# A change to a kernel

A Trainium2 kernel in Tile. Each change is traced through the code before it is run; then its result is given, and at the end why.

## The inputs

From the reference program:

~~~python
D_MODEL = 1024
BATCH = 1
SEQ = 256
DEPTH = 2
GRID_W = 64
EPS = 1e-6
Q_BLOCK = 128
ROPE_THETA = 10000.0
NEG_INF = -1e30
N_GROUPS = 4
GROUP_WIDTH = D_MODEL // N_GROUPS
MIX_WIDTH = N_GROUPS * GROUP_WIDTH
D_FF = 256 * ((8 * D_MODEL // 3 + 255) // 256)
NA_HEAD_DIM = 64
NA_HEADS = GROUP_WIDTH // NA_HEAD_DIM
NA_KH = 8
NA_KW = 16
MLA_HEADS = 4
MLA_V = GROUP_WIDTH // MLA_HEADS
MLA_NOPE = 64
MLA_ROPE = 32
MLA_Q_RANK = D_MODEL // 4
MLA_KV_RANK = D_MODEL // 8
DIFF_HEADS = 4
DIFF_V = GROUP_WIDTH // DIFF_HEADS
DIFF_QK = DIFF_V // 2
GQA_HEADS = 4
GQA_KV_HEADS = 2
GQA_DIM = GROUP_WIDTH // GQA_HEADS
T5_BUCKETS = 32
T5_MAX_DIST = 128
A_IN = 3 * NA_HEADS * NA_HEAD_DIM
B_IN = MLA_Q_RANK + MLA_KV_RANK + MLA_ROPE
C_IN = 3 * DIFF_HEADS * DIFF_V
D_IN = (GQA_HEADS + 2 * GQA_KV_HEADS) * GQA_DIM
IN_WIDTH = A_IN + B_IN + C_IN + D_IN
IN_SPLITS = [A_IN, A_IN + B_IN, A_IN + B_IN + C_IN]
DEPTH_2 = 1
HEAD_DIM = 64
RMS_EPS = 1e-6
NEG_INF_2 = -1e30
MOBA_TOPK = 3
def setup_inputs(seed=0):
    out = dict(first_inputs(seed))
    for name, value in second_inputs(seed + 1).items():
        if name != "x":
            out[name + "_2"] = value
    return out
def setup_inputs(seed=0):
    import zlib
    import numpy as np
    out = dict(_drawn_inputs(seed))
    spreads = {}
    factors = {'na_q_norm': 3.113,
     'na_k_norm': 3.04,
     'mla_q_lat_norm': 3.051,
     'mla_q_norm': 3.572,
     'mla_k_norm': 2.885,
     'diff_q_norm': 4.296,
     'diff_k_norm': 3.743,
     'gqa_q_norm': 3.563,
     'gqa_k_norm': 2.885,
     'ffn2_norm': 2.677,
     'pool_scale_2': 2.994,
     'sink_logits_2': 27.181}
    for name, (base, spread) in spreads.items():
        noise = np.random.default_rng([zlib.crc32(name.encode()), seed]).standard_normal(out[name].shape)
        drawn = base * np.exp(spread * noise) if base else spread * noise
        out[name] = __import__('jax').numpy.asarray(drawn.astype(out[name].dtype))
    for name, factor in factors.items():
        out[name] = (out[name] * factor).astype(out[name].dtype)
    return out
~~~

## The kernel

This version passes the check below. Parts that the changes do not touch are left out, as marked.

~~~python
import math
from contextlib import ExitStack
import numpy as np
import concourse.bass as bass
import concourse.tile as tile
from concourse import mybir
from concourse._compat import with_exitstack
F = mybir.dt.float32
R = mybir.dt.float32r
ACTF = mybir.ActivationFunctionType
ALU = mybir.AluOpType
AX = mybir.AxisListType
S = 256
D = 1024
# ... lines 15 to 49 left out
class Clock:
# ... lines 51 to 76 left out
    def ring(self, tag, bufs, ap):
        r = self.rings.setdefault(tag, [])
        r.append(ap.tensor.name)
        if len(r) > bufs:
            old = r[-1 - bufs]
            t = max((e[2] for b in (self.writes, self.reads) for e in b.pop(old, ())),
                    default=0.0)
            self._note(self.reads, ap, t, "dma")
# ... lines 85 to 98 left out
class Engine:
    def __init__(self, eng, name, clock, tc):
        self._eng, self._clock, self.name, self._tc = eng, clock, name, tc
    def __getattr__(self, op):
        f = getattr(self._eng, op)
        def call(*args, **kw):
# ... lines 105 to 110 left out
            sb = all(v.space != bass.MemoryType.PSUM for v in aps)
            if self.name == "act":
                cost = 55 + 0.84 * n + sum(93 for k in ("scale", "bias", "accum_out")
                                           if not isinstance(kw.get(k, 1.0), float))
            elif self.name == "dve":
# ... lines 116 to 125 left out
class Weights:
    UNIT = 1024
    def __init__(self, nc, act, dve, clock, stage, whi, wlo):
        self.nc, self.act, self.dve, self.clock = nc, act, dve, clock
# ... lines 130 to 133 left out
    def add(self, ap, k, n, per, cols=None):
        v = ap.rearrange("(k p) n -> p k n", p=128)
        if cols is not None:
# ... lines 137 to 139 left out
        for m in per if isinstance(per, list) else [per] * (k // per):
            assert m * n <= self.UNIT
            self.units.append((v[:, k0:k0 + m, :], m, n))
            k0 += m
        assert k0 == k
    def load(self):
        if self.units:
            src, per, n = self.units.pop(0)
            t = self.stage.tile([128, self.UNIT], F, tag="st", name="st")[:, :per * n]
            self.nc.sync.dma_start(out=t.rearrange("p (k n) -> p k n", n=n), in_=src)
            i = len(self.here) - N_STAGE
            at = max(self.here[-1:] + [self.cut_at[i] + 2000 if i >= 0 else 0.0]) + 1400
            self.here.append(at)
            self.clock.wrote(t, at)
            self.staged.append((t, n))
    def cut(self):
        if not self.staged:
            self.load()
        if self.staged:
            w, cols = self.staged.pop(0)
            m = w.shape[1]
            hi = self.whi.tile([128, self.UNIT], R, tag="hi", name="hi")[:, :m]
            lo = self.wlo.tile([128, self.UNIT], R, tag="lo", name="lo")[:, :m]
            self.clock.ring("hi", N_SPLIT, hi)
            self.clock.ring("lo", N_SPLIT, lo)
            self.act.activation(out=hi, in_=w, func=ACTF.Copy)
            n = len(self.cut_at)
            self.dve.tensor_tensor(out=lo, in0=w, in1=hi, op=ALU.subtract)
            self.cut_at.append(self.clock.t["dve"])
            self.ready.append(tuple(z.rearrange("p (k n) -> p k n", n=cols)
# ... lines 170 to 175 left out
    def get(self):
# ... lines 177 to 179 left out
        return (self.got - 1,) + self.ready.pop(0)
    def end(self, w):
        self.ended.add(w[0])
@with_exitstack
def decoder(ctx, tc, a, out):
    nc = tc.nc
    clock = Clock()
    act, dve, gps = (Engine(e, n, clock, tc) for e, n in (
        (nc.scalar, "act"), (nc.vector, "dve"), (nc.gpsimd, "pool")))
    PSUM = bass.MemoryType.PSUM
# ... lines 190 to 196 stand in the diff
    xt_p = pool("xt", 1)
    big = pool("big", 1)
    ws = Weights(nc, act, dve, clock, pool("stage", N_STAGE), whi_p, wlo_p)
    keep = pool("keep", 1)
    gain_p = pool("gain", 1)
    xg_p = pool("xg", 2)
    junk_p = pool("junk", 1)
    stat = pool("stat", 3)
    b1 = ctx.enter_context(ExitStack())
    wk = pool("wk", 2, b1)
# ... lines 207 to 233 left out
    for nm, n in IN2_ORDER:
        ws.add(a["w_in_2"], 8, n, 1024 // n, (IN2[nm], IN2[nm] + n))
    for c in range(0, 3 * D, 512):
        ws.add(a["w_in_2"], 8, 512, 2, (IN2["g"] + c, IN2["g"] + c + 512))
    for br in "cba":
        ws.add(a[f"w_proj_{br}_2"], 4, D, 1)
    ws.add(a["w_out_2"], 8, D, 1)
    x = keep.tile([128, 2, D], F, name="x")
# ... lines 242 to 247 stand in the diff
        return ap.rearrange("p (h d) -> p h d", d=d)
    def tok(t):
        return slice(t * 128, (t + 1) * 128)
    def half(h):
        return slice(h * 512, (h + 1) * 512)
    def psM():
        ps = mm_p.tile([128, 512], F, tag="mm", name="mmps")
        clock.ring("mm", 4, ps)
        return ps
    def psT():
# ... lines 258 to 266 stand in the diff
        nc.sync.dma_start(out=g, in_=ap.partition_broadcast(128))
        return g
    def mm(ps, lhsT, rhs, start, stop):
        clock.op("pe", _free(rhs) / 2.4 * (4 if rhs.dtype == F else 1) + 3, [ps], [lhsT, rhs])
        nc.tensor.matmul(ps, lhsT=lhsT, rhs=rhs, start=start, stop=stop)
    def T(ps, src):
        clock.op("pe", 110, [ps], [src])
        nc.tensor.transpose(ps, src, ident)
    def acc(pss, xh, xl, w, j, first, last):
        _, wh, wl = w
        for ps, c0, n in pss:
            mm(ps, xh, wh[:, j, c0:c0 + n], first, False)
            mm(ps, xh, wl[:, j, c0:c0 + n], False, False)
        for ps, c0, n in pss:
            mm(ps, xl, wh[:, j, c0:c0 + n], False, last)
    def rpow(ss, n, inv, tag):
        m = stat.tile([128, n], F, tag=f"m{tag}{n}", name="ms")
        dve.tensor_scalar(m, ss, inv, EPS, op0=ALU.mult, op1=ALU.add)
        r = stat.tile([128, n], F, tag=f"r{tag}{n}", name="r")
# ... lines 286 to 288 left out
        I = mybir.dt.int32
        dve.tensor_scalar(r.bitcast(I), m.bitcast(I), -0.5, float(0x5f3759df), op0=ALU.mult,
                          op1=ALU.add)
        q = stat.tile([128, 16], F, tag="q", name="q", bufs=1)[:, :n]
        for _ in range(3):
            dve.scalar_tensor_tensor(out=q, in0=m, scalar=-0.5, in1=r, op0=ALU.mult,
                                     op1=ALU.mult)
            dve.tensor_tensor(out=q, in0=q, in1=r, op=ALU.mult)
            dve.scalar_tensor_tensor(out=r, in0=q, scalar=1.5, in1=r, op0=ALU.add, op1=ALU.mult)
        return r
    def square_sum(src, tag):
        junk = junk_p.tile([128, D], mybir.dt.bfloat16, tag="junk", name="junk")
        ss = stat.tile([128, 1], F, tag="ss" + tag, name="ss")
        act.activation(out=junk[:, :src.shape[1]], in_=src, func=ACTF.Square, accum_out=ss)
        return ss
    def copy(i, out, in_):
        if i % 2:
            dve.tensor_copy(out, in_)
        else:
            act.activation(out=out, in_=in_, func=ACTF.Copy)
    def scaled(out, ps, s):
        act.activation(out=out, in_=ps, func=ACTF.Copy, scale=s)
    def less(lo, ps, s, hi):
        dve.scalar_tensor_tensor(out=lo, in0=ps, scalar=s, in1=hi.bitcast(F), op0=ALU.mult,
                                 op1=ALU.subtract)
    def split_out(hi, lo, ps, scale=None):
        if scale is None:
            act.activation(out=hi, in_=ps, func=ACTF.Copy)
            dve.tensor_tensor(out=lo, in0=ps, in1=hi, op=ALU.subtract)
        else:
            scaled(hi, ps, scale)
            less(lo, ps, scale, hi)
    def trans_split(hi, lo, src, scale=None):
        ps = psT()
        m = src.shape[1] // 128
        for j in range(m):
            T(ps[:, tok(j)], src[:, tok(j)])
        if scale is None or scale.shape[1] == 1:
            split_out(hi, lo, v3(ps[:, :128 * m], 128), scale)
        else:
            for j in range(m):
                scaled(hi[:, j], ps[:, tok(j)], scale[:, j:j + 1])
            for j in range(m):
                less(lo[:, j], ps[:, tok(j)], scale[:, j:j + 1], hi[:, j])
    bg = []
    def spawn(gen, first=False, at=None):
        at = clock.last if at is None else at
        bg.insert(0 if first else len(bg), [gen, at, at])
    def timed(f, *args):
        before, clock.last = clock.last, 0.0
        f(*args)
        end = clock.last
        clock.last = max(before, end)
        return end
    def resume(e):
        clock.last = e[2]
# ... lines 345 to 363 left out
        for _ in range(n):
# ... lines 365 to 368 left out
    def drain_until(cond):
        while not cond():
            if not run_ready():
                e = min((e for e in bg if not callable(e[1])), key=lambda e: e[1])
                clock.wait_pe(e[1])
# ... lines 374 to 377 left out
    class Norm:
# ... lines 379 to 390 left out
        def finish(self, t):
            r = rpow(square_sum(x[:, t, :], f"x{t}"), 1, 1.0 / D, f"x{t}")
            if self.final is not None:
                for h in range(2):
                    sl = x[:, t, half(h)]
                    dve.scalar_tensor_tensor(out=sl, in0=sl, scalar=r,
                                             in1=self.final[:, half(h)],
                                             op0=ALU.mult, op1=ALU.mult)
                r2 = rpow(square_sum(x[:, t, :], "f"), 1, 1.0 / D, "f")
                dve.tensor_tensor(out=r, in0=r, in1=r2, op=ALU.mult)
            rstd[t] = r
    def proj(K, n, per, evac, skew=False):
        ps = [psM() for _ in range(2)]
        per = per if isinstance(per, list) else [per] * (K // per)
        block = len(per) if skew else 1
        k0 = 0
        for u0 in range(0, len(per), block):
            w = [get() for _ in range(block)]
# ... lines 409 to 424 left out
    def wide(order, hi, lo, blocks, evac, before=None):
        nk = len(order)
        pss = [[psM() for _ in range(2)] for _ in range(2)]
        i0 = 0
        for b in blocks:
            w = [get() for _ in range(b)]
            last = i0 + b == nk
            for t in range(2):
                for hs in ((0,), (1,)) if last else ((0, 1),):
                    for i in range(i0, i0 + b):
# ... lines 435 to 437 left out
                        acc([(pss[t][h], h * 512, 512) for h in hs], hi[:, k, tok(t)],
                            lo[:, k, tok(t)], w[i - i0], 0, i == 0, i == nk - 1)
                        if t == 1 and hs[-1] == 1:
                            ws.end(w[i - i0])
                        if i < nk - 1:
                            tick()
                    if last:
                        evac(t, hs[0], pss[t][hs[0]])
            i0 += b
    def ffn(norm_out, first=None):
        hTh = big.tile([128, KF, S], R, tag="bigA", name="hTh")
        hTl = big.tile([128, KF, S], R, tag="bigB", name="hTl")
        for c in range(6):
            n = min(512, DFF - 512 * c)
            g = {}
            def ev_gate(t, ps):
                g[t] = wk.tile([128, 512], F, tag=f"fg{t}", name="fg", bufs=1)
                act.activation(out=g[t][:, :n], in_=ps[:, :n], func=ACTF.Silu, scale=rstd[t])
            def ev_up(t, ps):
                h = wk.tile([128, 512], F, tag=f"fh{t}", name="fh", bufs=1)
                dve.scalar_tensor_tensor(out=h[:, :n], in0=ps[:, :n], scalar=rstd[t],
                                         in1=g[t][:, :n], op0=ALU.mult, op1=ALU.mult)
                ks = slice(4 * c, 4 * c + n // 128)
                spawn(step(trans_split, hTh[:, ks, tok(t)], hTl[:, ks, tok(t)], h[:, :n]), True)
            proj(8, n, first if first and c == 0 else 1024 // n, ev_gate, skew=c == 0)
            proj(8, n, 1024 // n, ev_up)
# ... lines 464 to 560 stand in the diff
        att["busy"] = True
        while i4 < n:
            now = clock.pe
            nxt = [now + 300]
            if i4 < i3:
                nxt.append(y_at[i4])
            if i3 < i2:
                nxt.append(p_at[i3])
            if i2 < i1:
# ... lines 570 to 577 stand in the diff
            elif i3 < i2 and p_at[i3] <= now and i3 == i4 and have_v():
                y_at[i3] = timed(values, i3)
# ... lines 580 to 593 stand in the diff
                    scored()
                yield 0
            else:
                yield max(now + 100, min(nxt))
    def mixers(l, cols, rows, nlam, norm_out):
        yT = big.tile([128, 2, 11, S], R, tag="bigA", name="yT")
        yTh, yTl = yT[:, 0], yT[:, 1]
        scratch = big.tile([128, KF * S], F, tag="bigB", name="scratch")
        bias = scratch[:, 0:4096].rearrange("p (t h k) -> p t h k", t=2, h=8)
# ... lines 603 to 606 left out
        for i, src in enumerate((a["t5b"], a["nab"][l])):
            for t in range(2):
                nc.sync.dma_start(out=bias[:, t, 4 * i:4 * i + 4, :],
                                  in_=src[:, tok(t), :].rearrange("h q k -> q h k"))
# ... lines 611 to 615 left out
        def square(src):
            sq = scratch[:, 4864:4864 + _free(src)]
            if len(src.shape) == 3:
                sq = heads(sq, src.shape[2])
            act.activation(out=sq, in_=src, func=ACTF.Square)
            return sq
        def head_rstd(u, h, d, tag):
            ss = stat.tile([128, h], F, tag=f"hss{h}", name="hss")
            dve.reduce_sum(out=ss, in_=heads(square(u), d), axis=AX.X)
            return rpow(ss, h, 1.0 / d, tag)
        def by_head(out, in_, r, h, d):
            dve.tensor_tensor(out=out, in0=in_, in1=r[:, :h, None].to_broadcast([128, h, d]),
                              op=ALU.mult)
        def new_y():
            return wk.tile([128, 2, 256], F, tag="y", name="y")
        def new_yn(t):
            return wk.tile([128, 256], F, tag="yn", name="yn", bufs=1)
        def new_v(nh):
            return wk.tile([128, 2, nh, 64], F, tag="v", name="v", bufs=3)
        def new_qk(i):
            if i % 2 == 0:
                return tuple(v3(xg_p.tile([128, D], F, tag="xg", name="qkT"), 256)
                             for _ in range(2))
            return tuple(wk.tile([128, 4, 256], F, tag=n, name=n, bufs=1) for n in ("qT", "kT"))
        def post_rms(y, beta, k0):
            def post(t):
# ... lines 642 to 646 left out
                dve.scalar_tensor_tensor(out=yn, in0=y[:, t, :], scalar=r, in1=row(beta),
                                         op0=ALU.mult, op1=ALU.mult)
# ... lines 649 to 652 left out
            return post
        def ev_u(u):
            return lambda t, ps: scaled(u[:, t, :], ps, rstd[t])
        def ev_v(v):
            return lambda t, ps: scaled(v[:, t, :, 0:64], heads(ps[:, :256]), rstd[t])
        def pair(z, j):
            return z[:, j].bitcast(R), z[:, j + 2].bitcast(R)
        def qk_transposed(u, new, colq, colk, scale, hd, free=None):
            qcol = stat.tile([128, 1], F, tag="qcol", name="qcol")
            dve.scalar_tensor_tensor(out=qcol, in0=col(colq), scalar=scale, in1=col(colk),
                                     op0=ALU.mult, op1=ALU.mult)
            nh = 512 // hd
            rs = []
            for t in range(2):
                rs.append(head_rstd(u[:, t, :], nh, hd, "h"))
                yield 0
            yield
            for t in range(2):
                uh = heads(u[:, t, :], hd)
                by_head(uh, uh, rs[t], nh, hd)
# ... lines 673 to 676 left out
            qT, kT = new()
# ... lines 678 to 689 left out
        def latent(um, w):
# ... lines 691 to 702 left out
            rq, rk, ssr, cg, qs, ks, rs, kds = ({} for _ in range(8))
            for t in range(2):
# ... lines 705 to 708 left out
                cg[t] = wk.tile([128, 384], F, tag="pr", name="cg")
                dve.tensor_tensor(out=cg[t], in0=u[:, :384], in1=row("lat"), op=ALU.mult)
# ... lines 711 to 718 left out
            for t in range(2):
# ... lines 720 to 723 left out
                q = qs[t] = heads(wk.tile([128, 512], F, tag=f"fh{t}", name="qe",
                                          bufs=1)[:, :384], 96)
                scaled(q, heads(ps[:, :384], 96), rq[t])
# ... lines 727 to 729 left out
                kv = heads(ps, 128)
                k = ks[t] = heads(wk.tile([128, 384], F, tag="pr", name="ke"), 96)
# ... lines 732 to 737 left out
            for t in range(2):
                u = um[t]
                ss = stat.tile([128, 8], F, tag="hss8", name="hss")
                dve.reduce_sum(out=ss[:, 0:4], in_=square(qs[t]), axis=AX.X)
                dve.reduce_sum(out=ss[:, 4:8], in_=square(ks[t][:, :, 0:64]), axis=AX.X)
                dve.tensor_scalar(ss[:, 4:8], ss[:, 4:8], ssr[t], None, op0=ALU.add)
                kr = stat.tile([128, 32], F, tag="kr", name="kr", bufs=2)
                kd = kds[t] = stat.tile([128, 32], F, tag="kd", name="kd", bufs=2)
                for o in (0, 16):
                    dve.tensor_tensor(out=kd[:, o:o + 16], in0=u[:, 400 - o:416 - o],
                                      in1=mB[:, t, 1, o:o + 16], op=ALU.mult)
                dve.tensor_tensor(out=kr, in0=u[:, 384:416], in1=mA[:, t, 1], op=ALU.mult)
                dve.tensor_tensor(out=kd, in0=kd, in1=kr, op=ALU.add)
                rs[t] = rpow(ss, 8, 1.0 / 96, "hm")
# ... lines 752 to 754 left out
            for t in range(2):
                q, k, r = qs[t], ks[t], rs[t]
                by_head(q, q, r, 4, 96)
                by_head(k[:, :, 0:64], k[:, :, 0:64], r[:, 4:8], 4, 64)
                by_head(k[:, :, 64:96], kds[t][:, None, :].to_broadcast([128, 4, 32]),
                        r[:, 4:8], 4, 32)
                qr = q[:, :, 64:96]
                tm = heads(scratch[:, 5376 + 128 * t:5504 + 128 * t], 32)
                for o in (0, 16):
                    dve.tensor_tensor(
                        out=tm[:, :, o:o + 16], in0=qr[:, :, 16 - o:32 - o],
                        in1=mB[:, t, 0, o:o + 16][:, None, :].to_broadcast([128, 4, 16]),
                        op=ALU.mult)
                dve.tensor_tensor(out=qr, in0=qr,
                                  in1=mA[:, t, 0][:, None, :].to_broadcast([128, 4, 32]),
                                  op=ALU.mult)
# ... lines 771 to 773 left out
            qT, kT = new_qk(1)
            for t in range(2):
                for src, dst in ((qs[t], qT), (ks[t], kT)):
                    ps = v3(psT(), 128)
                    for h in range(4):
                        T(ps[:96, h, :], src[:, h, :])
                    if dst is qT:
                        scaled(dst[:96, :, tok(t)], ps[:96], qcol[:96])
                    else:
                        copy(t, dst[:96, :, tok(t)], ps[:96])
                    yield 0
# ... lines 785 to 797 stand in the diff
            qT, kT = yield from qk_transposed(u, lambda: new_qk(0), "diff_q", "diff_k",
                                              32 ** -0.5, 32)
            gcol = stat.tile([128, 1], F, tag="gcol", name="gcol")
            dve.tensor_scalar(gcol, col("subln"), 1.0 - lambda_init(l), None, op0=ALU.mult)
            def post(t):
                r = head_rstd(y[:, t, :], 4, 64, "hy")
                yield
                yield lambda: "yn" not in held
                held.add("yn")
                yn = new_yn(t)
                by_head(heads(yn), heads(y[:, t, :]), r, 4, 64)
                yield
                trans_split(yTh[:, 4:6, tok(t)], yTl[:, 4:6, tok(t)], yn, gcol)
                held.discard("yn")
# ... lines 812 to 825 stand in the diff
            qT, kT = yield from qk_transposed(u, lambda: new_qk(0), "na_q", "na_k",
                                              64 ** -0.5, 64, lambda: "diff_s" in finished)
            yield lambda: (4, 1) in finished
# ... lines 829 to 841 stand in the diff
            u = [w[:, 0:384] for w in ug]
            v = [heads(w[:, 384:512]) for w in ug]
            g = row("gqa")
            for t in range(2):
                for z, s in ((0, 0.125), (1, 1.0)):
                    for tab, c0, g0 in ((gA, 64, 128 * z), (gB, 128, 128 * z + 64)):
                        dve.scalar_tensor_tensor(
                            out=tab[:, t, z], in0=cst[:, t, c0:c0 + 64], scalar=s,
                            in1=g[:, g0:g0 + 64], op0=ALU.mult, op1=ALU.mult)
            rs, prs = [], []
            for t in range(2):
                rs.append(head_rstd(u[t], 6, 64, "h"))
                yield 0
            yield
            for t in range(2):
                u6 = heads(u[t])
                by_head(u6, u6, rs[t], 6, 64)
                pr = heads(wk.tile([128, 384], F, tag="gpr", name="pr"))
                tm = heads(wk.tile([128, 384], F, tag="prt", name="prt", bufs=1))
                for z, (h0, h1) in enumerate(((0, 4), (4, 6))):
                    n = h1 - h0
                    us, ts = (w[:, h0:h1, :].rearrange("p h (c e i) -> p h c e i", c=2, e=2)
                              for w in (u6, tm))
                    bs = gB[:, t, z].rearrange("p (c e i) -> p c e i", c=2, e=2)
                    for e in range(2):
                        for c in range(2):
                            dve.tensor_tensor(
                                out=ts[:, :, c, e, :], in0=us[:, :, c, 1 - e, :],
                                in1=bs[:, c, e, :][:, None, :].to_broadcast([128, n, 16]),
                                op=ALU.mult)
                    dve.tensor_tensor(
                        out=u6[:, h0:h1, :], in0=u6[:, h0:h1, :],
                        in1=gA[:, t, z][:, None, :].to_broadcast([128, n, 64]), op=ALU.mult)
                sh = "p (s hp) d -> p s hp d"
                dve.tensor_tensor(
                    out=pr[:, 0:4, :].rearrange("p (hp s) d -> p s hp d", s=2),
# ... lines 878 to 881 left out
                prs.append(pr)
                yield 0
            yield lambda: "mla_s" in finished
            qT, kT = new_qk(1)
            for t in range(2):
                pr = prs[t]
                ps = psT()
                for j in range(3):
                    T(ps[:, tok(j)], pr[:, 2 * j:2 * j + 2, :].rearrange("p h d -> p (h d)"))
                p3 = v3(ps, 128)
                split_out(qT[:, 0:2, tok(t)].bitcast(R), qT[:, 2:4, tok(t)].bitcast(R), p3[:, 0:2])
                split_out(kT[:, 0, tok(t)].bitcast(R), kT[:, 2, tok(t)].bitcast(R), p3[:, 2])
                yield 0
            yield
            yield lambda: (2, 1) in finished
# ... lines 897 to 910 stand in the diff
        spawn(differential(ud, vd), at=proj(8, 512, 2, ev_u(ud), skew=True))
        um = [wk.tile([128, 512], F, tag=f"fg{t}", name="um", bufs=1)[:, :416] for t in range(2)]
        w = []
        spawn(latent(um, w),
              at=proj(8, 416, 2, lambda t, ps: scaled(um[t], ps[:, :416], rstd[t])))
        proj(8, 256, 4, ev_v(vd))
        finished.add("diff_v")
        w += [get(), get()]
        un = wk.tile([128, 2, 512], F, tag="u", name="u")
        vn = new_v(4)
        spawn(neighbourhood(un, vn), at=proj(8, 512, 2, ev_u(un)))
# ... lines 922 to 924 left out
        def ev_gqa(t, ps):
            if not ug:
                drain_until(lambda: "mla_um" in finished)
                ug.extend(wk.tile([128, 512], F, tag=f"fg{i}", name="ug", bufs=1)
                          for i in range(2))
            scaled(ug[t], ps, rstd[t])
        at = proj(8, 512, 2, ev_gqa)
        spawn(grouped(ug), at=at)
# ... lines 933 to 945 left out
    warm = psT()
    for _ in range(WARM):
        mm(warm[:, 0:128], zero, zero, True, True)
# ... lines 949 to 951 left out
    spawn(step(nrm.half, 1, 0), at=0)
    spawn(step(nrm.half, 1, 1), at=0)
    spawn(step(nrm.finish, 0), at=0)
    spawn(step(nrm.finish, 1), at=0)
    for l in range(L):
        ffn(Norm(gains[:, 3 * l + 1]), FIRST if l == 0 else None)
        if l == 0:
            nc.sync.dma_start(out=cst, in_=a["cst"].rearrange("(t p) c -> p t c", p=128))
            for n in (3, 6):
                dve.tensor_tensor(out=gains[:, n], in0=gains[:, n], in1=gains[:, 7 + n // 6],
                                  op=ALU.mult)
        rows = sc.tile([128, NROWS], F, tag="rows", name="rows")
        nc.sync.dma_start(out=rows, in_=a["rows"][l].partition_broadcast(128))
        cols = stat.tile([128, NCOLS], F, tag="cols", name="cols", bufs=2)
# ... lines 966 to 968 left out
        lp = stat.tile([128, 2, 32], F, tag="lp", name="lp", bufs=1)
        dve.tensor_tensor(out=lp, in0=lr[:, :, 0, :], in1=lr[:, :, 1, :], op=ALU.mult)
        ls = stat.tile([128, 2], F, tag="ls", name="ls", bufs=1)
        dve.reduce_sum(out=ls, in_=lp, axis=AX.X)
        act.activation(out=ls, in_=ls, func=ACTF.Exp)
        nlam = stat.tile([128, 1], F, tag="nlam", name="nlam", bufs=2)
        dve.tensor_tensor(out=nlam, in0=ls[:, 1:2], in1=ls[:, 0:1], op=ALU.subtract)
        dve.tensor_scalar(nlam, nlam, -lambda_init(l), None, op0=ALU.add)
        mixers(l, cols, rows, nlam, Norm(gains[:, 3 * l + 2]))
        ffn(Norm(gains[:, 3 * l + 3], load_gain(a["final_norm"][l])))
    b1.close()
    one = pool("one", 1)
    wk = pool("wk2", 2)
# ... lines 982 to 994 left out
    nsink = one.tile([128, 8], F, name="nsink")
    nc.sync.dma_start(out=nsink, in_=a["sink_logits_2"].partition_broadcast(128))
    dve.tensor_scalar(nsink, nsink, -1.0, None, op0=ALU.mult)
    r8 = one.tile([128, 2], F, name="r8")
    vm = one.tile([128, 2, 8, 64], F, name="vm")
    vs = one.tile([128, 2, 2, 64], F, name="vs")
    fin2 = set()
    def mask(i, n):
        return masks[:, i:i + n, :].rearrange("p a b -> p (a b)")
    def new_qk():
        return tuple(one.tile([128, 4, S], F, tag=n, name=n) for n in ("qT", "kT"))
    def ev_to(dst, c0=0):
        return lambda t, ps: scaled(dst[:, t, c0:c0 + 512], ps, rstd[t])
    def ev_cq(t, ps):
        dve.tensor_scalar(r8[:, t:t + 1], rstd[t], 0.125, None, op0=ALU.mult)
        scaled(um[:, t, 0:512], ps, r8[:, t:t + 1])
    def ev_bq(t, ps):
        scaled(ub[:, t, 0:512].rearrange("p (hp s d) -> p s hp d", s=2, d=64),
               ps.rearrange("p (s hp d) -> p s hp d", s=2, d=64), r8[:, t:t + 1])
    def ev_bkv(t, ps):
        scaled(ub[:, t, 512:640], ps[:, 0:128], rstd[t])
        scaled(vs[:, t], heads(ps[:, 128:256]), rstd[t])
    yc, yb = (wk.tile([128, 2, 512], F, tag="y", name="y") for _ in range(2))
    ya = one.tile([128, 2, 512], F, name="ya")
    def done(what):
        def post(t):
# ... lines 1021 to 1023 left out
        return post
    def moba():
        qT, kT = new_qk()
        for t in range(2):
            for i, dst in enumerate((qT, kT)):
                ps = psT()
                for j in range(4):
                    T(ps[:, tok(j)], um[:, t, 512 * i + 128 * j:512 * i + 128 * j + 128])
                copy(i, dst[:, :, tok(t)], v3(ps, 128))
                yield 0
# ... lines 1034 to 1046 stand in the diff
        qT, kT = new_qk()
        for t in range(2):
            ps = psT()
            for j in range(4):
                T(ps[:, tok(j)], ub[:, t, tok(j)])
            copy(0, qT[:, :, tok(t)], v3(ps, 128))
            yield 0
            ps = psT()
            T(ps[:, :128], ub[:, t, 512:640])
            copy(1, kT[:, 0, tok(t)], ps[:, :128])
            yield 0
        fin2.add("swa_T")
# ... lines 1059 to 1072 stand in the diff
        for t in range(2):
            ps = psT()
            for g in range(4):
                for k in range(t + 1):
                    mm(ps[:, tok(g)], ua[:, k, tok(g)], band[:, t + k, g, :], k == 0, k == t)
            copy(t, pT[t], v3(ps, 128))
            yield 0
        yield
        for t in range(2):
            ps = psT()
            for g in range(4):
                mm(ps[:, tok(g)], pT[t][:, g, :], pw[:, g, :], True, True)
            dve.tensor_tensor(out=ya[:, t, :], in0=ps, in1=psc, op=ALU.mult)
            yield 0
        fin2.add("pool")
    def silus():
        yield lambda: "z" in fin2 and (1, 1) in fin2
        for i in (2, 1, 0):
            act.activation(out=z[i], in_=z[i], func=ACTF.Silu)
            fin2.add(("z", i))
            yield
    def gated(br, y):
# ... lines 1095 to 1097 left out
        for t in range(2):
            dve.tensor_tensor(out=y[:, t, :], in0=y[:, t, :], in1=z[br][:, t, :], op=ALU.mult)
# ... lines 1100 to 1107 left out
    spawn(moba(), at=proj(8, 512, 2, lambda t, ps: scaled(vm[:, t], heads(ps), rstd[t])))
    proj(8, 512, 2, ev_bq)
    spawn(swa(), at=proj(8, 256, 4, ev_bkv))
    spawn(pooling(), at=proj(8, 512, 2, ev_to(ua)))
# ... lines 1112 to 1118 left out
    for br, y in ((2, yc), (1, yb), (0, ya)):
# ... lines 1120 to 1124 left out
    for i in (2, 1, 0):
        act.activation(out=gates[i], in_=gates[i], func=ACTF.Sigmoid)
    mTh = xt_p.tile([128, 8, S], R, tag="xTh", name="mTh")
    mTl = xt_p.tile([128, 8, S], R, tag="xTl", name="mTl")
    def merge(br):
        def evac(t, h, ps):
            g, m = gates[br][:, t, half(h)], merged[:, t, half(h)]
            dve.tensor_tensor(out=g, in0=ps, in1=g, op=ALU.mult)
# ... lines 1133 to 1144 left out
    def last(t, h, ps):
# ... lines 1146 to 1150 left out
        dve.tensor_tensor(out=xg[t][:, half(h)], in0=sl, in1=gf[:, half(h)], op=ALU.mult)
# ... lines 1152 to 1264 left out
~~~

## The check

Each version is built for the chip and then run in the instruction-level simulator with its race detector on. The run must end, and the outputs must be finite and agree with the reference within bounds. A version can fail by a data race, a semaphore race, a deadlock, NaN or inf, wrong values, a read of memory that it has not written, or a refusal by the build. The simulator fills memory that was never written with NaN and refuses most reads of bytes that still belong to an earlier tile. Tile gives a tile its slot at its first write; tiles of one tag take their slots in the order in which the code first writes them, while other ready work may be reordered; a deadlock over slots is found when the kernel is built.

## Change 1, to the kernel above

~~~diff
--- before.py
+++ after.py
@@ -190,7 +190,7 @@
     def pool(name, bufs, stack=ctx, **kw):
         return stack.enter_context(tc.tile_pool(name=name, bufs=bufs, **kw))
     mm_p = pool("mm", 4, space=PSUM)
-    s_p = [pool(f"s{i}", 1, space=PSUM) for i in range(2)]
+    s_p = pool("s", 1, space=PSUM)
     t_p = pool("tp", 2, space=PSUM)
     const = pool("const", 1)
     whi_p, wlo_p = pool("whi", N_SPLIT), pool("wlo", N_SPLIT)
@@ -242,6 +242,8 @@
     xTh = xt_p.tile([128, 8, S], R, tag="xTh", name="xTh")
     xTl = xt_p.tile([128, 8, S], R, tag="xTl", name="xTl")
     rstd = {}
+    def by_pair(ap):
+        return ap.rearrange("p (a b d) -> p a b d", b=2, d=64)
     def v3(ap, n):
         return ap.rearrange("p (k n) -> p k n", n=n)
     def heads(ap, d=64):
@@ -258,9 +260,9 @@
         ps = t_p.tile([128, 512], F, tag="t", name="tps")
         clock.ring("t", 2, ps)
         return ps
-    def psS(i):
-        ps = s_p[i].tile([128, 256], F, tag="s", name="sps")
-        clock.ring(f"s{i}", 1, ps)
+    def psS():
+        ps = s_p.tile([128, 2, 2, 256], F, tag="s", name="sps")
+        clock.ring("s", 1, ps)
         return ps
     def load_gain(ap):
         g = gain_p.tile([128, D], F, tag="g", name="gain")
@@ -464,97 +466,113 @@
         wide(range(KF), hTh, hTl, [1] * (KF - 4) + [4],
              lambda t, h, ps: norm_out.update(t, h, ps, 0.5), lambda k, t: k < KF - 2 or not bg)
     att = {"busy": False, "pt": 0}
-    def softmax_pv(jobs, post, scored=None, have_v=lambda: True):
-        n = len(jobs)
-        diff = "nlam" in jobs[0]
-        ns = 1 if diff else 2
-        E, PT, YT, yts = {}, {}, {}, {}
+    def softmax_pv(groups, post, scored=None, have_v=lambda: True):
+        n = len(groups)
+        diff = "nlam" in groups[0]
+        E, PT, YT = {}, {}, {}
+        def two(ap):
+            return ap.rearrange("p (a b) -> p a b", b=2)
         def scores(i):
-            jb = jobs[i]
-            w = jb["nk"] * 128
-            ps = [psS(s) for s in range(2)]
-            e = E[i] = wk.tile([128, 2, 256], F, tag="E", name="E")
-            for s in range(2):
-                q, k = jb["qk"][s]
-                if not isinstance(q, tuple):
-                    mm(ps[s][:, :w], q, k, True, True)
-                    continue
-                mm(ps[s][:, :w], q[0], k[0], True, False)
-                mm(ps[s][:, :w], q[0], k[1], False, False)
-                mm(ps[s][:, :w], q[1], k[0], False, True)
-            nm = stat.tile([128, 2], F, tag="nm", name="nm")
-            if jb["bias"] is not None:
-                mx = stat.tile([128, 2], F, tag="mx", name="mx")
+            g = groups[i]
+            w = g["nk"] * 128
+            ps = psS()
+            es = E[i] = [wk.tile([128, 2, 256], F, tag="E", name="E") for _ in range(2)]
+            for p in range(2):
                 for s in range(2):
-                    dve.tensor_tensor_reduce(
-                        out=e[:, s, :w], in0=ps[s][:, :w], in1=jb["bias"][s], scale=1.0,
-                        scalar=-3e38, op0=ALU.add, op1=ALU.max, accum_out=mx[:, s:s + 1])
-                dve.tensor_scalar(nm, mx, -1.0, None, op0=ALU.mult)
-                src = [e[:, s, :w] for s in range(2)]
+                    q, k = g["qk"][p][s]
+                    o = ps[:, s, p, :w]
+                    if not isinstance(q, tuple):
+                        mm(o, q, k, True, True)
+                        continue
+                    mm(o, q[0], k[0], True, False)
+                    mm(o, q[0], k[1], False, False)
+                    mm(o, q[1], k[0], False, True)
+            nm = stat.tile([128, 4], F, tag="nm", name="nm")
+            if g["bias"] is not None:
+                mx = stat.tile([128, 4], F, tag="mx", name="mx")
+                for p in range(2):
+                    for s in range(2):
+                        dve.tensor_tensor_reduce(
+                            out=es[p][:, s, :w], in0=ps[:, s, p, :w], in1=g["bias"][p][s],
+                            scale=1.0, scalar=-3e38, op0=ALU.add, op1=ALU.max,
+                            accum_out=mx[:, 2 * p + s:2 * p + s + 1])
+                    dve.tensor_scalar(nm[:, 2 * p:2 * p + 2], mx[:, 2 * p:2 * p + 2], -1.0, None,
+                                      op0=ALU.mult)
             else:
-                src = [ps[s][:, :w] for s in range(2)]
                 for s in range(2):
-                    dve.tensor_reduce(out=nm[:, s:s + 1], in_=src[s], axis=AX.X, op=ALU.max,
-                                      negate=True)
-            if "nsink" in jb:
-                dve.tensor_tensor(out=nm, in0=nm, in1=jb["nsink"], op=ALU.min)
-                es = stat.tile([128, 2], F, tag="es", name="es")
-                dve.tensor_tensor(out=es, in0=nm, in1=jb["nsink"], op=ALU.subtract)
-                act.activation(out=es, in_=es, func=ACTF.Exp)
-            sm = stat.tile([128, 2], F, tag="sm", name="sm")
-            for s in range(2):
-                act.activation(out=e[:, s, :w], in_=src[s], func=ACTF.Exp, bias=nm[:, s:s + 1],
-                               accum_out=sm[:, s:s + 1])
-            if "nsink" in jb:
-                dve.tensor_tensor(out=sm, in0=sm, in1=es, op=ALU.add)
-            rs = jb["rs"] = stat.tile([128, 2], F, tag="rs", name="rs", bufs=6)
+                    dve.tensor_reduce(out=two(nm)[:, :, s], in_=ps[:, s, :, :w], axis=AX.X,
+                                      op=ALU.max, negate=True)
+            if "nsink" in g:
+                dve.tensor_tensor(out=two(nm), in0=two(nm), in1=g["nsink"], op=ALU.min)
+                ex = stat.tile([128, 4], F, tag="es", name="es")
+                dve.tensor_tensor(out=two(ex), in0=two(nm), in1=g["nsink"], op=ALU.subtract)
+                act.activation(out=ex, in_=ex, func=ACTF.Exp)
+            sm = stat.tile([128, 4], F, tag="sm", name="sm")
+            for p in range(2):
+                for s in range(2):
+                    e, c = es[p][:, s, :w], 2 * p + s
+                    act.activation(out=e, in_=e if g["bias"] is not None else ps[:, s, p, :w],
+                                   func=ACTF.Exp, bias=nm[:, c:c + 1], accum_out=sm[:, c:c + 1])
+            if "nsink" in g:
+                dve.tensor_tensor(out=sm, in0=sm, in1=ex, op=ALU.add)
+            rs = g["rs"] = stat.tile([128, 4], F, tag="rs", name="rs", bufs=6)
             dve.reciprocal(out=rs, in_=sm)
             if diff:
-                cf = stat.tile([128, 1], F, tag="cf", name="cf")
-                dve.scalar_tensor_tensor(out=cf, in0=sm[:, 0:1], scalar=jb["nlam"],
-                                         in1=rs[:, 1:2], op0=ALU.mult, op1=ALU.mult)
-                dve.scalar_tensor_tensor(out=e[:, 0, :], in0=e[:, 1, :], scalar=cf,
-                                         in1=e[:, 0, :], op0=ALU.mult, op1=ALU.add)
+                cf = stat.tile([128, 2], F, tag="cf", name="cf")
+                dve.scalar_tensor_tensor(out=cf, in0=two(sm)[:, :, 0], scalar=g["nlam"],
+                                         in1=two(rs)[:, :, 1], op0=ALU.mult, op1=ALU.mult)
+                for p in range(2):
+                    dve.scalar_tensor_tensor(out=es[p][:, 0, :], in0=es[p][:, 1, :],
+                                             scalar=cf[:, p:p + 1], in1=es[p][:, 0, :],
+                                             op0=ALU.mult, op1=ALU.add)
         def transposes(i):
-            nk = jobs[i]["nk"]
-            ps = psT().rearrange("p (s k q) -> p s k q", s=2, k=2)
-            PT[i] = wk.tile([128, 2, 2, 128], F, tag="PT", name="PT")
-            for s in range(ns):
-                for k in range(nk):
-                    T(ps[:, s, k, :], E[i][:, s, tok(k)])
-            copy(0, PT[i][:, :ns, :nk, :], ps[:, :ns, :nk, :])
+            nk = groups[i]["nk"]
+            PT[i] = []
+            if diff:
+                ps = psT().rearrange("p (s k q) -> p s k q", s=2, k=2)
+                pt = wk.tile([128, 2, 2, 128], F, tag="PT", name="PT")
+                for p in range(2):
+                    for k in range(nk):
+                        T(ps[:, p, k, :], E[i][p][:, 0, tok(k)])
+                copy(0, pt, ps)
+                PT[i] = [pt]
+            else:
+                for p in range(2):
+                    ps = psT().rearrange("p (s k q) -> p s k q", s=2, k=2)
+                    pt = wk.tile([128, 2, 2, 128], F, tag="PT", name="PT")
+                    for s in range(2):
+                        for k in range(nk):
+                            T(ps[:, s, k, :], E[i][p][:, s, tok(k)])
+                    copy(p, pt[:, :, :nk, :], ps[:, :, :nk, :])
+                    PT[i].append(pt)
             del E[i]
         def values(i):
-            jb = jobs[i]
-            ps = psT()[:, :128]
-            for s in range(ns):
-                r = slice(64 * s, 64 * s + 64)
-                for k in range(jb["nk"]):
-                    mm(ps[r, :], jb["v"][s][k], PT[i][:, s, k, :], k == 0, k == jb["nk"] - 1)
-            if diff and i % 2 == 0:
-                yts[0] = wk.tile([128, 128], F, tag="yt", name="yt")
-            elif not diff:
-                yts[0] = wk.tile([128, 128], F, tag="yt", name="yt")
-            yt = YT[i] = yts[0]
-            if diff:
-                r = slice(64 * (i % 2), 64 * (i % 2) + 64)
-                copy(0, yt[r, :], ps[0:64, :])
-            else:
-                copy(0, yt, ps)
+            g = groups[i]
+            w = 128 if diff else 256
+            ps = psT()[:, :w]
+            for p, pt in enumerate(PT[i]):
+                for s in range(2):
+                    v = g["v"][s] if diff else g["v"][p][s]
+                    for k in range(g["nk"]):
+                        mm(ps[64 * s:64 * s + 64, tok(p)], v[k], pt[:, s, k, :], k == 0,
+                           k == g["nk"] - 1)
+            yt = YT[i] = wk.tile([128, 256], F, tag="yt", name="yt", bufs=1)[:, :w]
+            copy(0, yt, ps)
             del PT[i]
         def finish(i):
-            if diff and i % 2 == 0:
-                return
-            ps = psT()[:, :128]
-            T(ps, YT[i])
+            g, yt = groups[i], YT.pop(i)
+            w = yt.shape[1]
+            ps = psT()[:, :w]
+            for p in range(w // 128):
+                T(ps[:, tok(p)], yt[:, tok(p)])
             if diff:
-                for j in (i - 1, i):
-                    dve.tensor_scalar(jobs[j]["y"], ps[:, 64 * (j % 2):64 * (j % 2) + 64],
-                                      jobs[j]["rs"][:, 0:1], None, op0=ALU.mult)
+                dve.tensor_tensor(out=g["y"], in0=heads(ps),
+                                  in1=two(g["rs"])[:, :, 0:1].to_broadcast([128, 2, 64]),
+                                  op=ALU.mult)
             else:
-                dve.tensor_tensor(out=jobs[i]["y"], in0=heads(ps),
-                                  in1=jobs[i]["rs"][:, :, None].to_broadcast([128, 2, 64]),
-                                  op=ALU.mult)
+                dve.tensor_tensor(
+                    out=g["y"], in0=ps.rearrange("p (a b d) -> p a b d", a=2, b=2),
+                    in1=two(g["rs"])[:, :, :, None].to_broadcast([128, 2, 2, 64]), op=ALU.mult)
         i1 = i2 = i3 = i4 = 0
         e_at, p_at, y_at = {}, {}, {}
         yield lambda: not att["busy"]
@@ -570,8 +588,8 @@
                 nxt.append(e_at[i2])
             if i4 < i3 and y_at[i4] <= now:
                 end = timed(finish, i4)
-                t = jobs[i4]["t"]
-                if post and (i4 == n - 1 or jobs[i4 + 1]["t"] != t):
+                t = groups[i4]["t"]
+                if post and (i4 == n - 1 or groups[i4 + 1]["t"] != t):
                     spawn(post(t), True, end)
                 i4 += 1
                 yield 0
@@ -580,14 +598,14 @@
                 att["pt"] -= 1
                 i3 += 1
                 yield 0
-            elif i2 < i1 and att["pt"] < 2 and e_at[i2] <= now:
+            elif i2 < i1 and att["pt"] < 1 and e_at[i2] <= now:
                 p_at[i2] = timed(transposes, i2)
                 att["pt"] += 1
                 i2 += 1
                 if i2 == n:
                     att["busy"] = False
                 yield 0
-            elif i1 < n and i1 - i2 < 2 and (i1 == 0 or e_at[i1 - 1] <= now + 300):
+            elif i1 < n and i1 == i2:
                 e_at[i1] = timed(scores, i1)
                 i1 += 1
                 if i1 == n and scored:
@@ -785,13 +803,13 @@
             yield
             jobs = []
             for t in range(2):
-                for p in range(2):
-                    hs = (2 * p, 2 * p + 1)
-                    jobs.append(dict(
-                        t=t, nk=2, bias=None,
-                        qk=[(qT[:96, h, tok(t)], kT[:96, h, :]) for h in hs],
-                        v=[[v[:, k, h, 0:64] for k in range(2)] for h in hs],
-                        y=heads(y[:, t, tok(p)])))
+                jobs.append(dict(
+                    t=t, nk=2, bias=None,
+                    qk=[[(qT[:96, 2 * p + s, tok(t)], kT[:96, 2 * p + s, :]) for s in range(2)]
+                        for p in range(2)],
+                    v=[[[v[:, k, 2 * p + s, 0:64] for k in range(2)] for s in range(2)]
+                       for p in range(2)],
+                    y=by_pair(y[:, t, :])))
             yield from softmax_pv(jobs, post_rms(y, "mla_beta", 2), lambda: finished.add("mla_s"))
         def differential(u, v):
             y = new_y()
@@ -812,14 +830,16 @@
                 finished.add((4, t))
             jobs = []
             for t in range(2):
-                for h in range(4):
-                    rs = [slice(64 * (h % 2) + 32 * m, 64 * (h % 2) + 32 * m + 32)
-                          for m in range(2)]
+                for j in range(2):
+                    rs = [[slice(64 * p + 32 * m, 64 * p + 32 * m + 32) for m in range(2)]
+                          for p in range(2)]
                     jobs.append(dict(
-                        t=t, nk=2, bias=[bias[:, t, h, :]] * 2, nlam=nlam,
-                        qk=[(pair(qT[r, :, tok(t)], h // 2), pair(kT[r], h // 2)) for r in rs],
-                        v=[[v[:, k, h, 0:64] for k in range(2)]],
-                        y=y[:, t, 64 * h:64 * h + 64]))
+                        t=t, nk=2, bias=[[bias[:, t, 2 * j + p, :]] * 2 for p in range(2)],
+                        nlam=nlam,
+                        qk=[[(pair(qT[r, :, tok(t)], j), pair(kT[r], j)) for r in rs[p]]
+                            for p in range(2)],
+                        v=[[v[:, k, 2 * j + p, 0:64] for k in range(2)] for p in range(2)],
+                        y=heads(y[:, t, tok(j)])))
             yield from softmax_pv(jobs, post, lambda: finished.add("diff_s"),
                                   lambda: "diff_v" in finished)
         def neighbourhood(u, v):
@@ -829,13 +849,15 @@
             y = new_y()
             jobs = []
             for t in range(2):
-                for p in range(2):
-                    jobs.append(dict(
-                        t=t, nk=2, bias=[bias[:, t, 4 + 2 * p + s, :] for s in range(2)],
-                        qk=[(pair(qT[64 * s:64 * s + 64, :, tok(t)], p),
-                             pair(kT[64 * s:64 * s + 64], p)) for s in range(2)],
-                        v=[[v[:, k, 2 * p + s, 0:64] for k in range(2)] for s in range(2)],
-                        y=heads(y[:, t, tok(p)])))
+                jobs.append(dict(
+                    t=t, nk=2, bias=[[bias[:, t, 4 + 2 * p + s, :] for s in range(2)]
+                                     for p in range(2)],
+                    qk=[[(pair(qT[64 * s:64 * s + 64, :, tok(t)], p),
+                          pair(kT[64 * s:64 * s + 64], p)) for s in range(2)]
+                        for p in range(2)],
+                    v=[[[v[:, k, 2 * p + s, 0:64] for k in range(2)] for s in range(2)]
+                       for p in range(2)],
+                    y=by_pair(y[:, t, :])))
             yield from softmax_pv(jobs, post_rms(y, "na_beta", 0),
                                   have_v=lambda: "na_v" in finished)
         def grouped(ug):
@@ -897,14 +919,13 @@
             y = new_y()
             jobs = []
             for t in range(2):
-                for hp in range(2):
-                    jobs.append(dict(
-                        t=t, nk=2, bias=None,
-                        qk=[(pair(qT[64 * s:64 * s + 64, :, tok(t)], hp),
-                             pair(kT[64 * s:64 * s + 64], 0))
-                            for s in range(2)],
-                        v=[[v[k][:, s, :] for k in range(2)] for s in range(2)],
-                        y=y[:, t, :].rearrange("p (s hp d) -> p s hp d", s=2, d=64)[:, :, hp, :]))
+                jobs.append(dict(
+                    t=t, nk=2, bias=None,
+                    qk=[[(pair(qT[64 * s:64 * s + 64, :, tok(t)], hp),
+                          pair(kT[64 * s:64 * s + 64], 0)) for s in range(2)]
+                        for hp in range(2)],
+                    v=[[[v[k][:, s, :] for k in range(2)] for s in range(2)]] * 2,
+                    y=y[:, t, :].rearrange("p (s hp d) -> p hp s d", s=2, d=64)))
             yield from softmax_pv(jobs, post_rms(y, "gqa_beta", 6))
         ud = wk.tile([128, 2, 512], F, tag="u", name="u")
         vd = new_v(4)
@@ -1034,13 +1055,16 @@
         yield
         jobs = []
         for t in range(2):
-            for hp in range(4):
+            for h0 in (0, 2):
+                hps = (h0, h0 + 1)
                 jobs.append(dict(
-                    t=t, nk=t + 1, bias=[mask(1 - t, t + 1)] * 2,
-                    qk=[(qT[64 * s:64 * s + 64, hp, tok(t)],
-                         kT[64 * s:64 * s + 64, hp, 0:128 * (t + 1)]) for s in range(2)],
-                    v=[[vm[:, k, 2 * hp + s, 0:64] for k in range(t + 1)] for s in range(2)],
-                    y=heads(yc[:, t, tok(hp)])))
+                    t=t, nk=t + 1, bias=[[mask(1 - t, t + 1)] * 2] * 2,
+                    qk=[[(qT[64 * s:64 * s + 64, hp, tok(t)],
+                          kT[64 * s:64 * s + 64, hp, 0:128 * (t + 1)]) for s in range(2)]
+                        for hp in hps],
+                    v=[[[vm[:, k, 2 * hp + s, 0:64] for k in range(t + 1)] for s in range(2)]
+                       for hp in hps],
+                    y=by_pair(yc[:, t, 128 * h0:128 * h0 + 256])))
         yield from softmax_pv(jobs, done(2), lambda: fin2.add("moba_s"))
     def swa():
         yield lambda: "moba_s" in fin2
@@ -1059,14 +1083,16 @@
         yield
         jobs = []
         for t in range(2):
-            for hp in range(4):
+            for h0 in (0, 2):
                 jobs.append(dict(
-                    t=t, nk=t + 1, bias=[mask(1, 1) if t == 0 else mask(2, 2)] * 2,
-                    nsink=nsink.rearrange("p (s hp) -> p s hp", s=2)[:, :, hp],
-                    qk=[(qT[64 * s:64 * s + 64, hp, tok(t)],
-                         kT[64 * s:64 * s + 64, 0, 0:128 * (t + 1)]) for s in range(2)],
-                    v=[[vs[:, k, s, 0:64] for k in range(t + 1)] for s in range(2)],
-                    y=yb[:, t, :].rearrange("p (s hp d) -> p s hp d", s=2, d=64)[:, :, hp, :]))
+                    t=t, nk=t + 1, bias=[[mask(1, 1) if t == 0 else mask(2, 2)] * 2] * 2,
+                    nsink=nsink.rearrange("p (s hp) -> p hp s", s=2)[:, h0:h0 + 2, :],
+                    qk=[[(qT[64 * s:64 * s + 64, hp, tok(t)],
+                          kT[64 * s:64 * s + 64, 0, 0:128 * (t + 1)]) for s in range(2)]
+                        for hp in (h0, h0 + 1)],
+                    v=[[[vs[:, k, s, 0:64] for k in range(t + 1)] for s in range(2)]] * 2,
+                    y=yb[:, t, :].rearrange("p (s hp d) -> p hp s d", s=2, d=64)
+                    [:, h0:h0 + 2]))
         yield from softmax_pv(jobs, done(1))
     def pooling():
         pT = [v3(gates[1][:, t, 512:1024], 128) for t in range(2)]
~~~

### Trace

1. The diff, hunk by hunk.
- Pools: two one-bank score pools become one pool `s`, bufs 1.
- `by_pair`: new view `p (a b d) -> p a b d`.
- `psS`: one tile [128, 2, 2, 256] fp32, tag "s".
- `scores`: four heads a group; two "E" tiles; `nm`, `mx`, `sm`, `es`, `rs` widen to 4 columns, `cf` to 2.
- `transposes`: one "PT" tile (diff) or two; `copy(p, ...)` alternates ScalarE and VectorE.
- `values`, `finish`: 256 columns of a "t" tile (128 for diff); "yt" becomes [128, 256], bufs 1.
- Loop gates: `att["pt"] < 1`, `i1 == i2`.
- Six job lists regrouped: latent, differential, neighbourhood, grouped, moba, swa.

2. PSUM space. The new tile is 2·2·256·4 = 4096 B a partition, two banks. Total 4 + 2 + 2 = 8 banks. `s` has stride 512 fp32, so `ps[:, s]` is bank s, and `p` picks columns 0..255 or 256..511. Each `o = ps[:, s, p, :w]` lies inside one bank. SBUF: "yt" goes from 2·512 B to 1·1024 B; the stat tiles grow by a few bytes.

3. Do two row tiles write one bank? The Trainium skill, "PSUM — Partial Sum Buffer", states that TensorE writes from different row tiles into one bank and quadrant at once collide, and that software must separate them. Tile gives two TensorE instructions queue order only, so one remedy under Tile is a separate PSUM tile for each row tile. The row tile is the start partition of `lhsT` and `rhs`. Per job:
- latent: `qT[:96, ...]`, start 0 for all four heads; one row position.
- neighbourhood, grouped, moba, swa: `qT[64 * s:64 * s + 64, ...]`; start 0 for s = 0, start 64 for s = 1, for both p. Bank 0 receives only start 0, bank 1 only start 64. Clean.
- differential: `rs[p][m] = slice(64p + 32m, 64p + 32m + 32)` and `qk[p][s]` uses `rs[p][s]`. K = 32, M = 128, N = 256.

4. Differential group 0 (t = 0, j = 0), in issue order; `pair` returns tuples, so three matmuls each:
- p 0, s 0: rows 0..31, bank 0, columns 0..255.
- p 0, s 1: rows 32..63, bank 1, columns 0..255.
- p 1, s 0: rows 64..95, bank 0, columns 256..511.
- p 1, s 1: rows 96..127, bank 1, columns 256..511.

Bank 0 is written from row tiles 0 and 64, bank 1 from 32 and 96, on all four quadrants. Before the change each `psS(s)` tile took one row tile per allocation, and the slot (bufs 1) was released only after the VectorE read, which put a semaphore chain between one row tile and the next. Now both row tiles write one allocation. The readers `tensor_tensor_reduce` are traced after all twelve matmuls, so no read of bank 0 lies between (p 0, s 0) and (p 1, s 0) in the dependency history. The columns are disjoint; between two TensorE writes Tile gives queue order only in any case.

5. Do the three bank-1 matmuls between them separate the pair? The Trainium skill, "TensorE: Matmul & The Clock Gate", states that matmuls start and end in program order, but that those on different row groups run concurrently, starting about 4 ns apart. A 256-column matmul lasts over 100 ns. Start order and end order do not give "the earlier has ended before the later starts". The three (p 0, s 1) matmuls share row group 32 and follow one another; whether that stretch outlasts the last row-0 matmul is a matter of timing, not of a wait. No printed line places a semaphore between the row-0 and row-64 writes to bank 0. The same holds for groups 1, 2 and 3 and for both layers. This is an unordered pair of PSUM bank accesses, present in the instruction stream on every schedule.

6. Written-bits in the score banks. Bank s holds group p 0 (start, middle, stop), then group p 1. The start of p 1 clears the bank's bits after p 0 has finished accumulating; data stays. With w = 128 (moba, swa at t = 0) columns 128..255 are unwritten, and every reader slices `:w`. No fault in the values.

7. `values`. Outputs `ps[64s:64s+64, tok(p)]`; `v[k]` and `pt[:, s, k, :]` span 128 partitions from 0, so one row tile. Groups run to completion one after another; s 0 uses quadrants 0-1, s 1 quadrants 2-3. All w columns of 128 partitions are written before `copy(0, yt, ps)`. For diff, `pt[:, p]` holds head 2j + p and `g["v"][s]` is head 2j + s; p loops once, w = 128. The indices agree.

8. Column maps. `mx`, `nm`, `sm`, `rs` use column 2p + s. Unbiased path: `two(nm)[:, :, s]` is columns s and 2 + s, input `ps[:, s, :, :w]` [128, 2, w] in one bank, reduced on X. Diff: `cf[:, p] = sm[2p]·nlam·rs[2p+1]`, and `finish` scales by `two(rs)[:, :, 0:1]`, column 2p. Matches the old per-head form. After the transposes in `finish`, the columns are (p, s, d). `by_pair` gives head 2p + s; grouped and swa use `p hp s d`, head 2s + hp and 4s + hp. `nsink` as `p hp s` sliced `h0:h0 + 2` is [128, 2, 2], aligned with `two(nm)`. Each VectorE instruction takes one PSUM input.

9. Slots. "E" (bufs 2): both taken by `scores(i)`; `i1 == i2` allows the next only after `transposes(i)` has traced its reads, and `busy` clears at i2 == n, after the last such reads. "PT" (bufs 2): `att["pt"] < 1` is shared by all callers and drops only after `values`. "yt" (bufs 1): within one call `i3 == i4` puts `finish(i)` before `values(i + 1)`. Across calls: A runs its last `values`; B needs scores, transposes and then values, and must not trace its write before A's `finish`. If it did, B's ScalarE copy would wait on A's TensorE reads, which need a "t" slot while B holds one of two. The order comes from `run_ready`, lines 345 to 363, which are left out; not decided here.

10. `copy(1, ...)` in `transposes` reads its own "t" tile on VectorE while ScalarE reads the other; two live tiles hold different banks. ScalarE and VectorE on one score bank are serialised by Tile's bank tracker.

11. Weighing. Space, indices, written bytes and the "E" and "PT" rings close on printed lines. The "yt" cycle is only possible and rests on unseen lines. The finding of steps 4 and 5 is certain in the stream: `o = ps[:, s, p, :w]` puts differential row tiles 0 and 64 into bank 0, and 32 and 96 into bank 1, with queue order alone between them. It is met in the first `differential` call of layer 0, the first mixer spawned. The forecast is a PSUM bank conflict, with a pass as the alternative should the intervening matmuls count as sufficient separation.

Verdict before the run: it fails with a data race (chance of passing: 30 in 100).

### Result

The version failed with a data race.

~~~text
PsumBankConflict: PSUM bank conflict (core 0): PE WRITE(sps_2050) and the earlier PE WRITE(sps_2050) both use PSUM bank 4, partitions 0-31, and nothing orders them: the earlier instruction is PE instruction #1079 and engine PE is only synchronized with PE instructions through #1050. PSUM collision: two Tensor Engine matmuls from different row tiles (stationary operands at SBUF partitions 0 and 64, tiling mode 32x128) write the same PSUM bank quadrant (partitions 0-127 and 0-127) without ordering. The PE array runs different row tiles of one tiling mode concurrently; on trn2 this is NRT error 1004 (PSUM_COLLISION) at 4 or more fp32 columns per matmul and silently wrong sums at 1-2 columns.
Prior Instruction I-2055 :  PE Matmult out=[dt.float32@sps_2050_set:[[1024, 128], [1, 256]]] in=[dt.float32r@qkT_1932_set:[[1024, 32], [1, 256]], dt.float32r@qkT_1931_set+512:[[1024, 32], [1, 128]]] start_tensor_calc=False stop_tensor_calc=True tile_size=(32, 128) tile_position=(0, 0) 
Current Instruction I-2059 :  PE Matmult out=[dt.float32@sps_2050_set+256:[[1024, 128], [1, 256]]] in=[dt.float32r@qkT_1932_set+65536:[[1024, 32], [1, 256]], dt.float32r@qkT_1931_set+65536:[[1024, 32], [1, 128]]] start_tensor_calc=True stop_tensor_calc=False tile_size=(32, 128) tile_position=(64, 0) 
~~~

## Trying a fix

Steps 4 and 5 found this fault. In the message, tile sps_2050 takes I-2055 from row tile 0 and I-2059 at offset 256 from row tile 64, both in bank 4; PE #1079 is later than the #1050 synchronised. A cross-engine wait must separate p 0 from p 1.

~~~diff
--- before.py
+++ after.py
@@ -478,4 +478,7 @@
             ps = psS()
             es = E[i] = [wk.tile([128, 2, 256], F, tag="E", name="E") for _ in range(2)]
+            nm = stat.tile([128, 4], F, tag="nm", name="nm")
+            if g["bias"] is not None:
+                mx = stat.tile([128, 4], F, tag="mx", name="mx")
             for p in range(2):
                 for s in range(2):
@@ -488,8 +491,5 @@
                     mm(o, q[0], k[1], False, False)
                     mm(o, q[1], k[0], False, True)
-            nm = stat.tile([128, 4], F, tag="nm", name="nm")
-            if g["bias"] is not None:
-                mx = stat.tile([128, 4], F, tag="mx", name="mx")
-                for p in range(2):
+                if g["bias"] is not None:
                     for s in range(2):
                         dve.tensor_tensor_reduce(
@@ -499,5 +499,5 @@
                     dve.tensor_scalar(nm[:, 2 * p:2 * p + 2], mx[:, 2 * p:2 * p + 2], -1.0, None,
                                       op0=ALU.mult)
-            else:
+            if g["bias"] is None:
                 for s in range(2):
                     dve.tensor_reduce(out=two(nm)[:, :, s], in_=ps[:, s, :, :w], axis=AX.X,
~~~

Each `tensor_tensor_reduce` of p 0 now stands before the p 1 matmuls. It waits for the p 0 matmuls, and Tile's bank tracking makes the p 1 matmuls wait for it, although the columns differ. The readers release the tile before the next group. No space is added. The remaining risks are the undecided "yt" order across calls, hidden so far by the first fault, and a changed schedule from the modelled clock; a pass is the likelier outcome. Chance of passing: 73 in 100.

The patched version passed the check.

The run confirms that readers traced between p 0 and p 1 order the row tiles; the patched version was not run on a chip. It cures `differential` but orders more than needed: in `neighbourhood`, `moba` and `swa`, also biased, each score bank takes a single row tile, yet their p 1 matmuls now wait for the p 0 reductions as well. The plan's "a cross-engine wait must separate" is too strict as a rule: row tiles that write different banks need no such wait, though this kernel has no bank to spare. The forecast's "hidden so far by the first fault" is false of a "yt" slot deadlock: the build had already succeeded.

## Why change 1 failed

The rule comes from the Trainium skill, "PSUM — Partial Sum Buffer": different row tiles must not write one bank and quadrant at once, and software has to separate them. In the passing kernel each `psS(s)` tile had one slot and took one row tile per allocation, so a reader stood between two row tiles. A chip is exposed too: at 256 columns an overlap raises error 1004 (not run).

The trace in hindsight. Steps 3 to 5 decided it: they listed the row tiles by bank and found no wait between them. Step 1 is wrong in one detail: a `differential` group holds two heads with two score maps each, not four heads.

The result settles the doubt of step 11: three intervening matmuls on row tile 32 do not count as ordering. Step 9 left the "yt" slot order to left-out lines; the patched version keeps `bufs=1` on "yt" and the same gates, and it built and ran without deadlock. The second pair, row tiles 32 and 96, is not reported; the patch puts a reader between those two as well.

To carry over. When several matmuls with K below 128 are packed into one PSUM tile, list the start partition of the operands for every write to each bank and quadrant. Where the index that picks columns inside a bank and quadrant also changes the row tile within one tiling mode, queue order is not enough: put a wait or an explicit drain between the two writes, for instance a wait through a reader on another engine, or give each row tile its own PSUM tile.
